# A change to a kernel

A Trainium2 kernel in raw Bass. Each change is traced through the code before it is run; then its result is given, and at the end why.

## The inputs

From the reference program:

~~~python
D_MODEL = 2048
BATCH = 1
SEQ = 256
DEPTH = 1
GRID_W = 64
D_MIX = D_MODEL
NH_A = 4
DH_A = D_MIX // 2 // NH_A
W_A = NH_A * DH_A
NH_B = 8
DH_B = (D_MIX - W_A) // NH_B
W_B = NH_B * DH_B
CHUNK = 64
WIN_ROWS_MAX = 8
WIN_COLS = 16
D_FF = ((8 * D_MODEL // 3 + 255) // 256) * 256
CONV_W = 3
N_MOD = 6
N_GATES = 4 * NH_A
IN_SIZES = (W_A, W_A, W_A, W_A, N_GATES, W_B, W_B, W_B)
IN_COLS = sum(IN_SIZES)
IN_SPLITS = tuple(int(s) for s in np.cumsum(IN_SIZES)[:-1])
EPS = 1e-6
DEPTH_2 = 2
N_MIXERS = 2
N_A = (DEPTH_2 + N_MIXERS - 1) // N_MIXERS
N_B = DEPTH_2 // N_MIXERS
NORM_EPS = 1e-6
SGU_BLOCK = 128
SGU_WIDTH = 2 * D_MODEL
SGU_GROUPS = 16
SGU_GROUP_DIM = SGU_WIDTH // SGU_GROUPS
MLA_HEADS = 16
Q_LORA_RANK = 448
KV_LORA_RANK = 512
QK_NOPE_DIM = 128
QK_ROPE_DIM = 64
V_HEAD_DIM = 128
MLA_WIDTH = MLA_HEADS * V_HEAD_DIM
ROPE_THETA = 10000.0
Q_BLOCK = 128
_drawn_inputs = setup_inputs
def setup_inputs(seed=0):
    out = dict(first_inputs(seed))
    for name, value in second_inputs(seed + 1).items():
        if name != "x":
            out[name + "_2"] = value
    return out
def setup_inputs(seed=0):
    import zlib
    import numpy as np
    out = dict(_drawn_inputs(seed))
    spreads = {}
    factors = {'g_norm1': 8.0,
     'g_head_a': 8.0,
     'rpb': 8.0,
     'g_norm2': 8.0,
     'conv_b': 8.0,
     'ada_b_2': 3.246,
     'post_g_2': 2.752,
     'sgu_norm_g_2': 6.012,
     'sgu_b_s_2': 5.077,
     'mla_q_norm_g_2': 8.0,
     'mla_kv_norm_g_2': 3.817}
    for name, (base, spread) in spreads.items():
        noise = np.random.default_rng([zlib.crc32(name.encode()), seed]).standard_normal(out[name].shape)
        drawn = base * np.exp(spread * noise) if base else spread * noise
        out[name] = __import__('jax').numpy.asarray(drawn.astype(out[name].dtype))
    for name, factor in factors.items():
        out[name] = (out[name] * factor).astype(out[name].dtype)
    return out
~~~

## The kernel

This version passes the check below. Parts that the changes do not touch are left out, as marked.

~~~python
from contextlib import ExitStack
import concourse.bass as bass
import numpy as np
from concourse import mybir
F32 = mybir.dt.float32
F32R = mybir.dt.float32r
ALU = mybir.AluOpType
ACT = mybir.ActivationFunctionType
AX = mybir.AxisListType
P = 128
D = 2048
KC = D // P
T = 256
# ... lines 14 to 23 left out
NH_A, DH_A = 4, 256
# ... lines 25 to 36 left out
SCALE_B = DH_B ** -0.5
# ... lines 38 to 64 left out
STAGE_OF = [(n, j) for n in STAGES for j in range(NPIECES[n])]
SH1, SC1, GA1, SH2, SC2, GA2, S0, C0, G0, S1, C1, G1 = range(12)
UNITS = 2
UCOLS = D // UNITS
APIECES = 16
APIECE = D // P // APIECES * UCOLS
QUARTERS = 4
QCOLS = D // QUARTERS
FIRST_PIECES = QUARTERS * KC
K_PE = [[3, 6, 9, 12], [3, 6, 9, 12], [3, 6, 9, 12], [3, 6, 9]]
FIRST_LOADS = [KC + 3, 2 * KC - 1, 2 * KC + 3]
K_DVE = [[k for k in range(KC) if k not in K_PE[q]] for q in range(QUARTERS)]
N_PE = [sum(len(K_PE[i]) for i in range(q)) for q in range(QUARTERS + 1)]
N_DVE = [sum(len(K_DVE[i]) for i in range(q)) for q in range(QUARTERS + 1)]
FIRST_SPLITS = [(1, 11), (2, 1), (2, 10)]
FIRST_USED = N_DVE[QUARTERS]
ADA_SPANS = [("ka", 4, 12, 18), ("va", 0, 8, 14), ("qb", 0, 16, 28), ("vb", 0, 14, 17), ("w_out", 0, 13, 19),
             ("w_up0", 0, 40, 32), ("w_down0", 0, 32, 18), ("w_up1", 0, 44, 36), ("w_down1", 0, 26, 10), ("sgu_v", 3, 29, 40),
             ("sgu_u", 0, 32, 24), ("sgu_z", 0, 32, 24), ("sgu_out", 0, 28, 24), ("lat", 0, 20, 16)]
ADA_AT, _p = {}, FIRST_PIECES
for _s, _j, _slots, _n in ADA_SPANS:
    for _i in range(_n):
        _at = PBASE[_s] + _j + _i * _slots // _n
        ADA_AT.setdefault(_at, []).append(_p)
        _p += 1
assert _p == 12 * UNITS * APIECES
FOLDS = [(GA1, 1), (SH2, 2), (GA2, 1), (S0, 2), (G0, 1), (S1, 2), (G1, 1)]
FOLD_UNITS = 6
# ... lines 93 to 98 stand in the diff
for _name, _cols in [("c", KC), ("c2", KC), ("bias", 12 * KC), ("g1", KC), ("ghead", 8), ("g2", KC),
                     ("conv", FC * 4), ("gfinal", KC), ("pre", 2 * KC), ("post", 2 * KC), ("gsgu", SC),
                     ("gq", 4), ("gkv", 4), ("bi", 1)]:
    PCOL[_name] = _n
    _n += _cols
NPAR = _n
PAIRS = KC // 2
NORMS = ["norm2", "final"]
ADDED = {n: (PAIRS - 1) * (i + 1) for i, n in enumerate(NORMS)}
SQUARED = {n: (PAIRS + 1) * (i + 1) for i, n in enumerate(NORMS)}
SUMS = {n: i + 1 for i, n in enumerate(["norm1", "norm2", "final", "finalg", "pre1", "kv", "q"])}
PRE0_SPLITS = {9: 3}
NORM_STEPS = {"norm2": 12, "pre0": 12, "pre1": 11}
GAP_SPLITS = {"norm2": ("w_up0", 2), "pre0": ("sgu_v", 2), "pre1": ("lat", 2)}
SPLIT_SOONER = [("w_up0", 0), ("lat", 0), ("sgu_v", 0), ("sgu_v", 1)]
H_NORMS = ["norm1", "norm2", "pre0", "pre1"]
A_STEPS = {("va", 7): ("scores", 0), ("qb", 1): ("mix", 0), ("qb", 3): ("norm", 0),
           ("qb", 4): ("scores", 1), ("qb", 6): ("mix", 1), ("kb", 0): ("norm", 1),
           ("kb", 1): ("scores", 2), ("kb", 3): ("mix", 2), ("kb", 5): ("norm", 2),
           ("kb", 6): ("scores", 3), ("vb", 0): ("mix", 3), ("vb", 2): ("norm", 3)}
A_SQUARES = {("qb", 2): 0, ("qb", 7): 1, ("kb", 4): 2, ("vb", 1): 3}
B_WAVES = {("vb", 3): 0, ("vb", 4): 1, ("vb", 5): 2, ("vb", 7): 3, ("oa", 0): 4, ("oa", 1): 5, ("oa", 2): 6, ("oa", 3): 7,
           ("oa", 4): 8, ("oa", 5): 9}
W_IN_PIECES = [(n, j) for n in W_IN for j in range(8)]
class Chain:
    def __init__(self, eng, sem):
        self.eng, self.sem, self.count = eng, sem, 0
    def link(self, ins):
        ins.then_inc(self.sem, 1)
        self.count += 1
        self.eng.wait_ge(self.sem, self.count)
def build(nc, a):
    with ExitStack() as ctx:
# ... lines 132 to 148 left out
        def sem(name):
            return ctx.enter_context(nc.semaphore(name))
# ... lines 151 to 170 left out
        mods = sb("mods", [P, 12 * KC])
        gain = sb("gain", [P, 5, KC])
# ... lines 173 to 179 left out
        nt = sb("nt", [P, 4, T])
# ... lines 181 to 226 left out
        pre_bufs = [nt[:, 0:2, :], nt[:, 2:4, :], ssq[:, :, :], sqt[:, :, :]]
# ... lines 228 to 244 left out
        hd = [work(f"hd{j}", [P, 1408], o) for j, o in enumerate((0, 6144, 13568, 14976))]
# ... lines 246 to 249 left out
        v_lat = [at_(f"v_lat{g}", [P, TT, WCOLS], o) for g, o in enumerate((o_h + 4096, o_h + 5120, o_h + 6144, o_ssq))]
        pt = [work(f"pt{j}", [P, 384], o) for j, o in enumerate((1408, 7552))] + \
             [at_(f"pt{j}", [P, 384], o_nt + 384 * (j - 2)) for j in (2, 3)]
        pm = [ctx.enter_context(nc.psum_tensor(f"pm{b}", [P, 512], F32)) for b in range(2)]
        px = [ctx.enter_context(nc.psum_tensor(f"px{b}", [P, 512], F32)) for b in range(4)]
# ... lines 255 to 349 left out
        y_ready = sem("y_ready")
        y_hi_ready = sem("y_hi_ready")
        y_lo_ready = sem("y_lo_ready")
        lat_sq = sem("lat_sq")
        lat_normed = sem("lat_normed")
        lat_hi_ready = sem("lat_hi_ready")
        lat_lo_ready = sem("lat_lo_ready")
        kr_rot = sem("kr_rot")
        kr_ready = sem("kr_ready")
        kr_twice = sem("kr_twice")
        kro_ready = sem("kro_ready")
        m_proj = sem("m_proj")
        m_qn = sem("m_qn")
        m_rope = sem("m_rope")
        m_scores = sem("m_scores")
        m_negmax = sem("m_negmax")
        m_exp = sem("m_exp")
        m_probs = sem("m_probs")
        m_pt = sem("m_pt")
        m_ptsb = sem("m_ptsb")
        m_num = sem("m_num")
        m_gated = sem("m_gated")
        m_hi = sem("m_hi")
        o_ready = sem("o_ready")
        y_sq = sem("y_sq")
        y_ms = sem("y_ms")
        y_std = sem("y_std")
        diag_ready = sem("diag_ready")
# ... lines 378 to 383 stand in the diff
        mixw_full = [sem(f"mixw_full{s}") for s in range(4)]
        bank_free = [sem(f"bank_free{b}") for b in range(3)]
        head_free = [sem(f"head_free{j}") for j in range(HBANKS)]
        def flat(ap):
            return ap.rearrange("p a b -> p (a b)")
        def pcol(name, c, rows=slice(0, P)):
            c = c + PCOL[name]
            return par[rows, c:c + 1] if isinstance(c, int) else par[rows, bass.ds(c, 1)]
        def pcols(name, n, c=0):
            return par[:, PCOL[name] + c:PCOL[name] + c + n]
        def mod(v, c):
            c = c + v * KC
            return mods[:, c:c + 1] if isinstance(c, int) else mods[:, bass.ds(c, 1)]
        def over(ap, n):
            return ap.unsqueeze(1).to_broadcast([ap.shape[0], n, ap.shape[1]])
        def halves(ap, n=2):
            return ap.rearrange("p (a b) -> p a b", a=n)
        def whole(ap):
            return ap.bitcast(F32)
        def both(ap):
            return lambda c: (ap[:, c, :], ap[:, c, 0:T])
        def piece(stage, j):
            return PBASE[stage] + j
        def done(stage, c):
            return PBASE[stage] + (c + 1) * COLUMNS[stage][1]
        def bank(stage, n):
            return ring[(UBASE[stage] + n) % 3]
        def freed(stage, n):
# ... lines 412 to 422 left out
        def first_used(p):
            q, k = divmod(p, KC)
            if k in K_PE[q]:
                return ada_rowed, N_PE[q] + K_PE[q].index(k) + 1
            return ada_used, N_DVE[q] + K_DVE[q].index(k) + 1
        def ada_used_by(p):
            return first_used(p) if p < FIRST_PIECES else (ada_used, p - FIRST_PIECES + FIRST_USED + 1)
        block = ctx.enter_context(nc.Block())
        @block.sync
        def _(sp):
            sp.dma_start(par[:, :], a["par"]).then_inc(const_in, 16)
            sp.dma_start(flat(x[:, :, :]), a["x"]).then_inc(x_in, 16)
            def load_piece(q):
                stage, j = STAGE_OF[q]
                if q >= SLOTS:
                    sp.wait_ge(piece_done, q - SLOTS + 1)
                src = a["w_in"][q] if stage in W_IN else a[stage][j]
                sp.dma_start(raw_(q, elems(q)), src).then_inc(slot_full[q % SLOTS], 16)
            for p in range(FIRST_PIECES):
                if p >= 8:
                    sp.wait_ge(*first_used(p - 8))
                sp.dma_start(first_buf(p), a["ada"][p]).then_inc(ada_full[p % 8], 16)
                if p == 7:
                    sp.dma_start(gw[:, :], a["gate_w"]).then_inc(mix_const_in, 16)
                    sp.dma_start(ident[:, :], a["ident"]).then_inc(ident_in, 16)
                if p in FIRST_LOADS:
                    load_piece(FIRST_LOADS.index(p))
            for q in range(len(FIRST_LOADS), TOTAL):
                load_piece(q)
                if q == len(FIRST_LOADS):
# ... lines 453 to 459 stand in the diff
        def _(pe):
            def fold_group(n):
                v, count = FOLDS[n]
                if n == 0:
                    pe.wait_ge(sel_in, 16)
                    pe.wait_ge(unit_taken, 2 * QUARTERS)
                else:
                    pe.wait_ge(fold_taken, n)
                pe.wait_ge(*ada_used_by((v + count) * UNITS * APIECES - 1))
                s = v * UNITS % FOLD_UNITS
                src = fold[:, s:s + count * UNITS, :].rearrange("p u (c j) -> p (u c) j", j=P // BLOCK)
                for j in range(P // BLOCK):
                    lo = P - BLOCK - BLOCK * j
                    mm = pe.matmul(pv[:, 0:count * KC], sel[:, lo:lo + P], src[:, :, j], start=(j == 0), stop=(j == 3))
                mm.then_inc(fold_summed, 1)
            def columns(stage, c, src, need=None, late=None, order=None):
                n = UBASE[stage] + c
                dst, kc, parts = ring[n % 3], 0, COLUMNS[stage][1]
                if n >= 3:
                    pe.wait_ge(bank_free[n % 3], n // 3)
                for part in range(parts):
                    q = piece(stage, c * parts + part)
                    count = elems(q) // P
                    if late is not None:
                        late()
                    pe.wait_ge(lo_ready, q + 1)
                    wh, wl = (halves(w(q, count * P), count) for w in (hi_, lo_))
                    for n_, k in enumerate(order or range(count)):
                        if need is not None and kc % 4 == 0:
# ... lines 489 to 560 left out
            def sum_squares(halves_):
# ... lines 562 to 565 left out
                for name, half in halves_:
                    pe.wait_ge(*((sqg_added, PAIRS - 1) if half else (sq_added, ADDED[name])))
# ... lines 568 to 571 left out
                for j in range(2):
                    for name, half in halves_:
                        pe.wait_ge(*((sqg_ready, PAIRS + j) if half else (sq_ready, SQUARED[name] - 1 + j)))
# ... lines 575 to 578 left out
            def keep_running(n):
                for _ in range(n):
                    pe.matmul(px[3][:, 0:T], ones[:, :], par[:, 0:T], start=True, stop=True)
            def h_needed(norm):
                return lambda kc: pe.wait_ge(h_ready, H_NORMS.index(norm) * KC + kc + 1)
# ... lines 584 to 589 left out
            for p in range(PAIRS):
                pe.wait_ge(x_sq, p + 1)
                for j in range(2):
                    mm = pe.matmul(pn[:, 0:T], ones[:, :], pre_bufs[p % 4][:, j, :], start=(p + j == 0), stop=(p + j == PAIRS))
                mm.then_inc(x_sq_taken if p < PAIRS - 1 else ss_ready, 1)
# ... lines 595 to 791 left out
            def pair_sum(p):
                buf = pre_bufs[p % 4]
                if p < PAIRS - 1:
                    pe.wait_ge(pre_added, p + 1)
                    pe.matmul(pn[:, 0:T], ones[:, :], buf[:, 0, :], start=(p == 0), stop=False).then_inc(pre_summed, 1)
                else:
                    pe.wait_ge(pre_sq, PAIRS)
# ... lines 799 to 813 left out
            for p in range(PAIRS):
# ... lines 815 to 820 left out
                mm.then_inc(y_turned, 1)
                if p >= 2:
                    pair_sum(p - 2)
            pair_sum(PAIRS - 2)
            pair_sum(PAIRS - 1)
            pe.wait_ge(x_ready, PAIRS)
# ... lines 827 to 914 left out
                if s >= 2:
                    transposes(s - 2)
                project(s, (3,))
            values(MH - 3)
            scores(MH - 1)
            for j in range(2):
                pe.wait_ge(head_free[j], MH // HBANKS)
            def last_heads(kc):
                if kc == 2:
                    transposes(MH - 2)
                if kc == 4:
                    values(MH - 2)
                if kc == 5:
                    transposes(MH - 1)
                if kc == 8:
                    values(MH - 1)
                pe.wait_ge(o_ready, kc + 1)
            for blk in range(TOKENS["mla_out"]):
                tokens("mla_out", blk, last_heads if blk == 0 else None)
            fold_group(6)
            def post1_turn(kc, tt):
                if kc == 12:
                    pe.wait_ge(*freed("mla_out", NUSES["mla_out"] - 2 + tt))
                return scaled_turn(px[kc // 2 % 4], y_tok, diag, kc, tt)
            for n in range(4, 6):
                pe.wait_ge(*freed("mla_out", n))
            pe.wait_ge(diag_ready, 3)
            for kc in range(8):
                post1_turn(kc, 0)
# ... lines 944 to 950 stand in the diff
                    mm = post1_turn(kc, 1)
                mm.then_inc(y_turned, 1)
        @block.scalar
        def _(act):
            chain = Chain(act, act_step)
            def split(q):
                if q >= HSLOTS:
                    act.wait_ge(piece_done, q - HSLOTS + 1)
                n = elems(q)
                act.wait_ge(slot_full[q % SLOTS], (q // SLOTS + 1) * 16)
                act.activation(hi_(q, n), raw_(q, n), ACT.Copy).then_inc(hi_ready, 1)
            def load_ada(p):
                act.wait_ge(*ada_used_by(p - ASLOTS if p >= FIRST_PIECES + ASLOTS else p - 8))
                act.dma_start(ada[:, p % ASLOTS, :], a["ada"][p]).then_inc(ada_full[p % ASLOTS], 16)
            def begin(stage, j=0, ahead=True):
                q = piece(stage, j)
                if ahead and q + AHEAD < TOTAL:
                    split(q + AHEAD)
                for p in ADA_AT.get(q - 1, ()):
                    if p + ASLOTS < 12 * UNITS * APIECES:
                        load_ada(p + ASLOTS)
            def first_half(stage, c, dst, src=None):
                act.wait_ge(piece_done, done(stage, c))
                act.activation(dst, bank(stage, c)[:, 0:T], ACT.Copy).then_inc(half_out, 1)
            def summed(stage, c):
                act.wait_ge(*freed(stage, c))
            def squares(name, p, src):
                if p:
                    act.wait_ge(sq_added, p + ADDED[name] - (PAIRS - 1))
                act.activation(flat(sqt[:, :, :]), src, ACT.Square).then_inc(sq_ready, 1)
# ... lines 981 to 987 left out
            def modulate(norm, shift, chunks=range(KC)):
                k = H_NORMS.index(norm)
                for kc in chunks:
# ... lines 991 to 993 left out
                    act.activation(h[:, kc, 0:T], nt[:, kc % 4, :], ACT.Identity, bias=mod(shift, kc)).then_inc(hh_ready, 1)
            act.wait_ge(const_in, 16)
            act.activation(flat(csil[:, :, :]), pcols("c", 2 * KC), ACT.Silu).then_inc(silu_c, 1)
            act.wait_ge(x_in, 16)
            for p in range(PAIRS):
# ... lines 999 to 1050 left out
            def b_wave(w):
                if 0 <= w - 1 < NH_B:
# ... lines 1053 to 1056 left out
                    act.activation(flat(pt_b[hd_ % 2][:, :, :]), px[hd_ % 4][:, :], ACT.Copy).then_inc(b_ptsb, 1)
# ... lines 1058 to 1070 left out
            for part, j in W_IN_PIECES:
# ... lines 1072 to 1077 left out
                if (part, j) == ("ka", 4):
                    act.wait_ge(unit_summed, 2 * QUARTERS)
                    act.dma_start(flat(bias_b[:, :, :]), a["bias_b"]).then_inc(bias_in, 16)
# ... lines 1081 to 1106 left out
                if (part, j) == ("qa", 0):
                    act.wait_ge(bcol_ready, 1)
                    act.activation(flat(bcol[:, 1, :, :]), flat(bcol[:, 1, :, :]), ACT.Exp).then_inc(ecol_ready, 1)
# ... lines 1110 to 1120 left out
            def x_pair(p):
                return flat(x[:, 2 * p:2 * p + 2, :])
# ... lines 1123 to 1143 left out
            def final_squares(p):
# ... lines 1145 to 1147 left out
                for j in range(2):
                    sg = act.activation(sqtg[:, j, :], x[:, 2 * p + j, :], ACT.Square, scale=pcol("gfinal", 2 * p + j))
                sg.then_inc(sqg_ready, 1)
            def last_final_squares(j):
                summed("w_down1", KC - 2 + j)
                last_square("final", j)
                if j == 0:
                    act.wait_ge(sqg_added, PAIRS - 1)
                act.activation(sqtg[:, j, :], x[:, KC - 2 + j, :], ACT.Square, scale=pcol("gfinal", KC - 2 + j)).then_inc(sqg_ready, 1)
            for half in range(2):
                up, down = f"w_up{half}", f"w_down{half}"
                for i in range(FH):
# ... lines 1160 to 1170 left out
                    act.activation(conv[:, k % 2, :], gpad[:, k % 2, 0:T], ACT.Identity, bias=pcol("conv", k * 4 + 3),
                                   scale=pcol("conv", k * 4)).then_inc(tap_ready, 1)
# ... lines 1173 to 1273 left out
            for p in range(PAIRS):
# ... lines 1275 to 1322 left out
                act.wait_ge(head_free[hn % HBANKS], hn // HBANKS + 1)
                act.activation(h[:, hn, 0:T], zo[:, hn, :], ACT.Copy).then_inc(m_hi, 1)
            def exponents(hn):
                j = hn % HBANKS
                act.wait_ge(m_negmax, hn + 1)
                for lo, tt in ((0, 0), (P, 1)):
                    keys = P * (tt + 1)
                    ex = act.activation(pr[j][:, lo:lo + keys], pr[j][:, lo:lo + keys], ACT.Exp, bias=small_m[j // 2][:, j % 2, 1, tt:tt + 1],
                                        accum_out=small_m[j // 2][:, j % 2, 2, tt:tt + 1])
                ex.then_inc(m_exp, 1)
            def turned(hn):
                j = hn % HBANKS
                act.wait_ge(m_pt, hn + 1)
                act.activation(pt[j][:, :], px[j][:, 0:3 * P], ACT.Copy).then_inc(m_ptsb, 1)
            for s in range(MH + 3):
                if 1 <= s <= MH:
                    projected(s - 1)
                if s < MH:
                    begin("heads", s)
                if s >= 3:
                    head_high(s - 3)
                if 1 <= s <= MH:
                    exponents(s - 1)
                if 2 <= s < MH + 2:
                    turned(s - 2)
                if s >= MH:
                    begin("mla_out", s - MH)
            act.activation(stat[0][:, 11:12], ones[:, 0:1], ACT.Sqrt)
            for blk in range(TOKENS["mla_out"]):
# ... lines 1352 to 1357 stand in the diff
            tt_ = dve.tensor_tensor
            ts_ = dve.tensor_scalar
            stt = dve.scalar_tensor_tensor
            def split(q):
                dve.wait_ge(hi_ready, q + 1)
                n = elems(q)
                tt_(lo_(q, n), raw_(q, n), whole(hi_(q, n)),
                    ALU.subtract).then_inc(lo_ready, 1)
            def add_ada(p):
                u, k = divmod(p, APIECES)
                cond, dst = 0 if u < 6 * UNITS else 1, acc[:, :]
                dve.wait_ge(ada_full[p % ASLOTS], p // ASLOTS * 16 + 16 - FIRST_PIECES // 8 * 16)
                w, c = ada[:, p % ASLOTS, :], csil[:, cond, k:k + 1]
                if k == 0:
                    ins = ts_(dst, w, c, None, ALU.mult)
                else:
                    ins = stt(dst, w, c, dst, ALU.mult, ALU.add)
                if k == APIECES - 1:
                    chain.link(ins)
                    turned = ada[:, p % ASLOTS, :]
                    chain.link(dve.transpose(turned, acc[:, :]))
                    ins = dve.tensor_reduce(fold[:, u % FOLD_UNITS, :], turned.rearrange("p (j b) -> p j b", b=BLOCK), AX.X, ALU.add)
                ins.then_inc(ada_used, 1)
                dve.wait_ge(*ada_used_by(p))
            def take_group(n):
                v, count = FOLDS[n]
                cols = slice(v * KC, (v + count) * KC)
                dve.wait_ge(fold_summed, n + 1)
                tt_(mods[:, cols], pv[:, 0:count * KC], par[:, PCOL["bias"] + v * KC:PCOL["bias"] + (v + count) * KC],
                    ALU.add).then_inc(fold_taken, 1)
                dve.wait_ge(fold_taken, n + 1)
            def take(q, v):
                dve.wait_ge(unit_summed, 2 * q + 2 - v)
                cols = slice(v * KC + 4 * q, v * KC + 4 * q + 4)
                tt_(mods[:, cols], unit_bank[v][:, 0:4], par[:, PCOL["bias"] + cols.start:PCOL["bias"] + cols.stop],
                    ALU.add).then_inc(unit_taken, 1)
# ... lines 1394 to 1402 left out
            def second_half(stage, c, dst):
                dve.wait_ge(half_out, halved(stage, c))
                tt_(dst, dst, bank(stage, c)[:, T:2 * T], ALU.add).then_inc(freed(stage, c)[0], 1)
            def first_piece(q, k):
# ... lines 1407 to 1409 left out
                if k == 0:
                    ins = ts_(dst, first_buf(p), c, None, ALU.mult)
                else:
                    dve.wait_ge(ada_used, N_DVE[q] + K_DVE[q].index(k))
                    ins = stt(dst, first_buf(p), c, dst, ALU.mult, ALU.add)
                ins.then_inc(ada_used, 1)
            def first_xn(q):
                take(q, 1)
                cols = slice(4 * q, 4 * q + 4)
                chain.link(stt(gain[:, 0, cols], mods[:, SC1 * KC + cols.start:SC1 * KC + cols.stop], 1.0, pcols("g1", 4, 4 * q),
                               ALU.add, ALU.mult))
                if q:
                    dve.wait_ge(h_ready, 4 * q)
                for kc in range(4 * q, 4 * q + 4):
                    stt(nt[:, kc % 4, :], x[:, kc, :], gain[:, 0, kc:kc + 1], rstd[:, :], ALU.mult, ALU.mult).then_inc(xn_ready, 1)
            def first_low(q):
                for kc in range(4 * q, 4 * q + 4):
                    dve.wait_ge(hh_ready, kc + 1)
                    stt(h[:, kc, T:2 * T], nt[:, kc % 4, :], mod(SH1, kc), whole(h[:, kc, 0:T]), ALU.add, ALU.subtract).then_inc(h_ready, 1)
            def clear_squares(*more):
                for buf in more:
                    dve.memset(flat(buf[:, :, :]), 0.0)
                chain.link(dve.memset(flat(ssq[:, :, :]), 0.0))
            def add_squares(name, p):
                dve.wait_ge(sq_ready, p + 1 + SQUARED[name] - (PAIRS + 1))
                tt_(ssq[:, :, :], ssq[:, :, :], sqt[:, :, :], ALU.add).then_inc(sq_added, 1)
            def rsqrt_mean(name, width, half=0, dst=rstd, src=pn):
                dve.wait_ge(ss_ready, SUMS[{"final": "finalg", "kv": "q"}.get(name, name)])
                ts_(rstd[:, :], src[:, half * T:(half + 1) * T], 1.0 / width, EPS, ALU.mult, ALU.add).then_inc(ms_ready, 1)
                dve.wait_ge(std_ready, SUMS[name])
                chain.link(dve.reciprocal(dst[:, :], rstd[:, :]))
            def modulation(norm, g, gc, scale):
                chain.link(stt(gain[:, H_NORMS.index(norm), :], mods[:, scale * KC:(scale + 1) * KC], 1.0, pcols(g, KC, gc),
                               ALU.add, ALU.mult))
            def normed(norm, shift):
                k = H_NORMS.index(norm)
                def xn(kc):
                    stt(nt[:, kc % 4, :], x[:, kc, :], gain[:, k, kc:kc + 1], rstd[:, :], ALU.mult, ALU.mult).then_inc(xn_ready, 1)
                for kc in range(3):
                    xn(kc)
                for kc in range(KC):
# ... lines 1451 to 1453 left out
                    stt(h[:, kc, T:2 * T], nt[:, kc % 4, :], mod(shift, kc), whole(h[:, kc, 0:T]), ALU.add, ALU.subtract).then_inc(h_ready, 1)
# ... lines 1455 to 1458 left out
            def residual(stage, c, gate):
                dve.wait_ge(piece_done, done(stage, c))
                xc, src = x[:, c, :], bank(stage, c)
                chain.link(stt(xc, src[:, 0:T], mod(gate, c), xc, ALU.mult, ALU.add))
                stt(xc, src[:, T:2 * T], mod(gate, c), xc, ALU.mult, ALU.add).then_inc(freed(stage, c)[0], 1)
# ... lines 1464 to 1466 left out
            for q in range(QUARTERS):
                for k in K_DVE[q]:
# ... lines 1469 to 1471 left out
                    if (q, k) == (0, 14):
                        dve.wait_ge(gw_hi_ready, 1)
                        tt_(gw_lo[:, :], gw[:, :], whole(gw_hi[:, :]), ALU.subtract).then_inc(gw_lo_ready, 1)
# ... lines 1475 to 1479 left out
                    if (q, k) in FIRST_SPLITS:
                        split(FIRST_SPLITS.index((q, k)))
# ... lines 1482 to 1485 left out
            def gate_step(n):
                if n == 0:
                    dve.wait_ge(gate_ps, 1)
                    chain.link(ts_(gates[G, 0, :], px[0][G, 0:T], pcol("bi", 0, G), None, ALU.add))
                    chain.link(ts_(gates[G, 1, :], px[0][64:GWIDE, 0:T], pcol("bi", 0, slice(64, GWIDE)), None, ALU.add))
                    stt(gates[G, 2, :], gates[G, 1, :], -1.0, gates[G, 1, :], ALU.mult, ALU.min).then_inc(gate_rows, 1)
                elif n == 1:
                    dve.wait_ge(gate_exp, 1)
                    chain.link(stt(gates[G, 1, :], gates[G, 1, :], 0.0, gates[G, 3, :], ALU.min, ALU.subtract))
                    for rows, step in ((slice(0, NH_A), 1), (slice(32, GROW), -1)):
                        chain.link(dve.tensor_tensor_scan(gates[rows, 4, ::step], ones[rows, 0:1].to_broadcast([NH_A, T]),
                                                          gates[rows, 1, ::step], 0.0, ALU.mult, ALU.add))
                    chain.link(tt_(gates[G, 5, :], gates[G, 0, :], gates[G, 4, :], ALU.subtract))
# ... lines 1499 to 1507 left out
            def a_head_scores(hd_):
# ... lines 1509 to 1513 left out
                for d in range(2):
                    tt_(halves(decay[:, d, :]), over(px[1 + d][:, 0:T], 2), halves(mask_a[:, d, :]), ALU.add).then_inc(a_arg, 1)
# ... lines 1516 to 1518 left out
            def a_head_mix(hd_):
# ... lines 1520 to 1525 left out
                chain.link(tt_(norm, den, norm, ALU.max))
                chain.link(dve.reciprocal(small_a[:, 0, :], small_a[:, 0, :]))
                for tc in range(TT):
                    ins = ts_(hf[:, tc, :], px[1][:, tc * DH_A:(tc + 1) * DH_A], small_a[:, 0, 2 * tc:2 * tc + 1], None, ALU.mult)
                chain.link(ins)
                for tc in range(TT):
                    ins = stt(hf[:, tc, :], px[2][:, tc * DH_A:(tc + 1) * DH_A], small_a[:, 0, 2 * tc + 1:2 * tc + 2], hf[:, tc, :],
                              ALU.mult, ALU.add)
                ins.then_inc(a_hf, 1)
            def a_head_mean(hd_):
                dve.wait_ge(a_sq, hd_ + 1)
                ts_(small_a[:, 2, 0:TT], small_a[:, 1, 0:TT], 1.0 / DH_A, EPS, ALU.mult, ALU.add).then_inc(a_ms, 1)
            def a_head_diagonal(hd_):
                dve.wait_ge(a_std, hd_ + 1)
                chain.link(dve.reciprocal(small_a[:, 3, 0:TT], small_a[:, 2, 0:TT]))
                for tc in range(TT):
                    ins = ts_(diag_a[:, tc, :], ident[:, :], small_a[:, 3, tc:tc + 1], None, ALU.mult)
                ins.then_inc(a_diag, 1)
            def a_head_norm(hd_):
                dve.wait_ge(a_turned, hd_ + 1)
                for ec in range(2):
                    ins = ts_(an[:, 2 * hd_ + ec, :], px[3][:, ec * T:(ec + 1) * T], pcol("ghead", 2 * hd_ + ec), None, ALU.mult)
                ins.then_inc(a_out, 1)
            bias_rows = flat(bias_b[:, :, :])
            def b_scale(hd_):
# ... lines 1551 to 1553 left out
                for tt in range(TT):
                    ins = ts_(s_b[j][:, tt, :], s_b[j][:, tt, :], small_b[:, j, 3, tt:tt + 1], None, ALU.mult)
                ins.then_inc(b_probs, 1)
            def b_arguments(hd_):
# ... lines 1558 to 1561 left out
                for tt in range(TT):
                    lo = hd_ * 6 * GRID_W + (2 - 2 * tt) * GRID_W
                    ins = stt(s_b[j][:, tt, :], px[hd_ % 4][:, tt * T:(tt + 1) * T], SCALE_B, bias_rows[:, lo:lo + T],
                              ALU.mult, ALU.add)
                chain.link(ins)
                chain.link(dve.tensor_reduce(small_b[:, j, 0, :], s_b[j][:, :, :], AX.X, ALU.max))
                ts_(small_b[:, j, 1, :], small_b[:, j, 0, :], -1.0, None, ALU.mult).then_inc(b_negmax, 1)
            def gated(p):
                dve.wait_ge(oa_gated, 2 * p + 2)
                pair = oa[:, 2 * p:2 * p + 2, :]
                tt_(pair, pair, an[:, 2 * p:2 * p + 2, :], ALU.mult).then_inc(a_gated, 1)
            def mix_low(dst, src, c, n):
                dve.wait_ge(mix_hi, n)
                tt_(dst[:, :, T:2 * T], src[:, c:c + 2, :], whole(dst[:, :, 0:T]), ALU.subtract).then_inc(mix_ready, 1)
            w_in_dst = {"ka": ka, "qa": qa, "oa": oa, "qb": qb, "kb": kb}
            for part, j in W_IN_PIECES:
# ... lines 1578 to 1588 left out
                if (part, j) == ("qa", 4):
                    dve.wait_ge(bias_in, 16)
                    dve.wait_ge(wmask_in, 16)
                    chain.link(tt_(bias_b[:, :, :], bias_b[:, :, :], over(wmask[:, :], NH_B * 6), ALU.add))
# ... lines 1593 to 1627 left out
            def gated_unit(up, i, k):
# ... lines 1629 to 1631 left out
                tt_(conv[:, k % 2, :], conv[:, k % 2, :], uu[:, k % 2, :], ALU.mult).then_inc(glu_ready, 1)
            def glu_low(k):
                dve.wait_ge(glu_hi_ready, k + 1)
                tt_(glu[:, k % FH, T:2 * T], conv[:, k % 2, :], whole(glu[:, k % FH, 0:T]), ALU.subtract).then_inc(glu_lo_ready, 1)
            def final_squares(p):
                dve.wait_ge(sqg_ready, p + 1)
                tt_(ssqg[:, :, :], ssqg[:, :, :], sqtg[:, :, :], ALU.add).then_inc(sqg_added, 1)
                add_squares("final", p)
            for half in range(2):
                up, down = f"w_up{half}", f"w_down{half}"
                for i in range(FH):
# ... lines 1643 to 1651 left out
                    chain.link(stt(conv[:, k % 2, :], gpad[:, k % 2, 1:T + 1], pcol("conv", k * 4 + 1), conv[:, k % 2, :], ALU.mult, ALU.add))
                    stt(conv[:, k % 2, :], gpad[:, k % 2, 2:T + 2], pcol("conv", k * 4 + 2), conv[:, k % 2, :], ALU.mult,
                        ALU.add).then_inc(conv_ready, 1)
# ... lines 1655 to 1669 left out
            k = H_NORMS.index("pre0")
            take_group(3)
            modulation("pre0", "pre", 0, C0)
            chain.link(tt_(gain[:, k, :], gain[:, k, :], pcols("gfinal", KC), ALU.mult))
            split(piece(*GAP_SPLITS["pre0"]))
            dve.wait_ge(ss_ready, SUMS["finalg"])
            chain.link(ts_(rs1[:, :], pn[:, 0:T], EPS / D, EPS * EPS, ALU.mult, ALU.add))
            stt(rstd[:, :], pn[:, T:2 * T], 1.0 / D, rs1[:, :], ALU.mult, ALU.add).then_inc(ms_ready, 1)
# ... lines 1678 to 1680 left out
            ts_(rs1[:, :], pn[:, 0:T], 1.0 / D, EPS, ALU.mult, ALU.add).then_inc(ms_ready, 1)
            dve.wait_ge(h_ready, 3 * KC)
            for s in range(4):
                ins = dve.memset(mixw[s][64:P, :, 0:64], 0.0)
            ins.then_inc(mix_zeroed, 1)
# ... lines 1686 to 1695 left out
            for tt in range(TT):
                chain.link(dve.tensor_reduce(stat[tt][:, 24:25], stat[tt][:, 0:8], AX.X, ALU.add))
                chain.link(ts_(stat[tt][:, 25:26], stat[tt][:, 24:25], -1.0 / SGU_W, None, ALU.mult))
                ts_(v_sgu[:, tt, :], v_sgu[:, tt, :], stat[tt][:, 25:26], None, ALU.add).then_inc(v_mean, 1)
            def mixed_group(g):
                dve.wait_ge(vm_ready, g + 1)
                bs = mixw[g // 2 % 4][:, g % 2, P:2 * P]
                for c in range(2):
                    ins = stt(halves(stmp[:, g % 2, c * T:(c + 1) * T]), halves(px[g % 4][:, c * T:(c + 1) * T]),
                              pcol("gsgu", 2 * g + c), over(bs, 2), ALU.mult, ALU.add)
                chain.link(ins)
                gg = gu[:, 2 * g:2 * g + 2, :]
                dve.wait_ge(gu_ready, 2 * g + 2)
                tt_(gg, gg, halves(stmp[:, g % 2, :]), ALU.mult).then_inc(vm_taken, 1)
            for c in range(SC):
                begin("sgu_u", c)
                second_half("sgu_u", c, gu[:, c, :])
                if c == 8:
                    dve.wait_ge(v_sq, 8)
                    for tt in range(TT):
                        chain.link(dve.tensor_reduce(stat[tt][:, 26:27], stat[tt][:, 16:24], AX.X, ALU.add))
                        ts_(stat[tt][:, 27:28], stat[tt][:, 26:27], 1.0 / SGU_W, EPS, ALU.mult, ALU.add).then_inc(v_var, 1)
# ... lines 1718 to 1728 left out
                    mixed_group(c - (SC - GROUPS))
            def y_product(c):
                dve.wait_ge(z_silu, c + 1)
                tt_(ztmp[:, c % 4, :], ztmp[:, c % 4, :], gu[:, c, :], ALU.mult).then_inc(y_ready, 1)
            def y_low(c):
                dve.wait_ge(y_hi_ready, c + 1)
                tt_(y[:, c, T:2 * T], ztmp[:, c % 4, :], whole(y[:, c, 0:T]), ALU.subtract).then_inc(y_lo_ready, 1)
            for c in range(SC):
                begin("sgu_z", c)
                if c >= 1:
                    y_product(c - 1)
                if c >= 2:
                    y_low(c - 2)
                second_half("sgu_z", c, ztmp[:, c % 4, :])
            def copy_out(stage, y_, n, first):
                dve.wait_ge(y_sq, first + n + 1)
                blk, tt = divmod(n, TT)
                dve.tensor_copy(y_[:, tt, blk * WCOLS:(blk + 1) * WCOLS], bank(stage, n)[:, :]).then_inc(freed(stage, n)[0], 1)
            def row_roots(stage, y_, dg, first):
                for tt in range(TT):
                    n = NUSES[stage] - TT + tt
                    dve.wait_ge(y_sq, first + n + 1)
                    chain.link(dve.tensor_reduce(stat[tt][:, 4:5], stat[tt][:, 0:4], AX.X, ALU.add))
                    ts_(stat[tt][:, 5:6], stat[tt][:, 4:5], 1.0 / D, EPS, ALU.mult, ALU.add).then_inc(y_ms, 1)
                    if tt == 0:
                        copy_out(stage, y_, n, first)
                    dve.wait_ge(y_std, first // 4 + tt + 1)
                    chain.link(dve.reciprocal(stat[tt][:, 7:8], stat[tt][:, 6:7]))
# ... lines 1757 to 1763 stand in the diff
                return ins
            def pair_added(p):
                dve.wait_ge(pre_sq, p + 1)
                buf = pre_bufs[p % 4]
                tt_(buf[:, 0, :], buf[:, 0, :], buf[:, 1, :], ALU.add).then_inc(pre_added, 1)
            for j in range(NPIECES["sgu_out"]):
                begin("sgu_out", j)
                if j == 0:
                    y_product(SC - 1)
                    y_low(SC - 2)
                    y_low(SC - 1)
                if j % 8 == 7 and j < 31:
                    for tt in range(TT):
                        copy_out("sgu_out", y0_tok, TT * (j // 8) + tt, 0)
            post_gain(0, G0)
            row_roots("sgu_out", y0_tok, diag0, 0)
            take_group(5)
            modulation("pre1", "pre", KC, C1)
            for p in range(PAIRS):
                dve.wait_ge(y_turned, p + 1)
                post_pair(p, px[1 + p % 3]).then_inc(x_ready, 1)
                if p:
                    pair_added(p - 1)
            split(piece(*GAP_SPLITS["pre1"]))
            rsqrt_mean("pre1", D)
            normed("pre1", S1)
            for c in range(8):
                begin("lat", c, ahead=("lat", c) not in SPLIT_SOONER)
                second_half("lat", c, lat[:, c, :])
            for c in range(MH):
                begin("mla_z", c)
                second_half("mla_z", c, zo[:, c, :])
                if c == 3:
                    rsqrt_mean("kv", KVR, 0, src=px[2])
                    for k in range(4):
                        ins = stt(lat[:, k, :], lat[:, k, :], pcol("gkv", k), rstd[:, :], ALU.mult, ALU.mult)
                    ins.then_inc(lat_normed, 1)
                    dve.wait_ge(lat_normed, 1)
                if c == 5:
                    rsqrt_mean("q", QR, 1, src=px[2])
                    for k in range(4):
                        rows = slice(0, P) if k < 3 else slice(64, P)
                        ins = stt(lat[rows, 4 + k, :], lat[rows, 4 + k, :], pcol("gq", k, rows), rstd[rows, :], ALU.mult, ALU.mult)
                    ins.then_inc(lat_normed, 1)
                    dve.wait_ge(lat_normed, 2)
                if c == 7:
                    for part in range(2):
                        k = slice(4 * part, 4 * part + 4)
                        dve.wait_ge(lat_hi_ready, part + 1)
                        tt_(lat_hl[:, k, T:2 * T], lat[:, k, :], whole(lat_hl[:, k, 0:T]), ALU.subtract).then_inc(lat_lo_ready, 1)
                if c == 11:
                    dve.wait_ge(kr_rot, 1)
                    tt_(krt, px[1][0:ROPE, 0:T], sin, ALU.mult)
                    chain.link(tt_(kr1, lat[0:ROPE, 7, :], cos, ALU.mult))
                    tt_(kr_sum, kr1, krt, ALU.add).then_inc(kr_ready, 1)
            for g in range(TOKENS["mla_v"]):
                begin("mla_v", g)
            def rope_products(hn):
                j = hn % HBANKS
                dve.wait_ge(m_qn, hn + 1)
                tt_(qr[j], bank_a[j][:, T:2 * T], turn, ALU.mult).then_inc(m_rope, 1)
            def head_out(hn):
                j = hn % HBANKS
                dve.wait_ge(m_num, hn + 1)
                tt_(zo[:, hn, :], zo[:, hn, :], bank_a[j][:, 0:T], ALU.mult).then_inc(head_free[j], 1)
            def head_low(hn):
                dve.wait_ge(m_hi, hn + 1)
                tt_(h[:, hn, T:2 * T], zo[:, hn, :], whole(h[:, hn, 0:T]), ALU.subtract).then_inc(o_ready, 1)
            def maxima(hn):
                j = hn % HBANKS
                dve.wait_ge(m_scores, hn + 1)
                chain.link(stt(pr[j], bank_a[j][:, 0:3 * P], SCALE_M, mask_m, ALU.mult, ALU.add))
# ... lines 1836 to 1838 left out
            def probabilities(hn):
                j = hn % HBANKS
                dve.wait_ge(m_exp, hn + 1)
                chain.link(dve.reciprocal(small_m[j // 2][:, j % 2, 3, :], small_m[j // 2][:, j % 2, 2, :]))
                for lo, tt in ((0, 0), (P, 1)):
                    keys = P * (tt + 1)
                    ins = ts_(pr[j][:, lo:lo + keys], pr[j][:, lo:lo + keys], small_m[j // 2][:, j % 2, 3, tt:tt + 1], None, ALU.mult)
                ins.then_inc(m_probs, 1)
            for s in range(MH + 3):
                if 1 <= s <= MH:
                    rope_products(s - 1)
                if s >= 3:
                    head_out(s - 3)
                if 1 <= s <= MH:
                    maxima(s - 1)
                if s < MH:
                    begin("heads", s)
                if 1 <= s <= MH:
                    probabilities(s - 1)
                if s >= 3:
                    head_low(s - 3)
                if s >= MH:
                    begin("mla_out", s - MH)
            blocks_out = TOKENS["mla_out"]
            for blk in range(blocks_out):
                for j in range(3 if blk == 0 else 0, 4):
                    begin("mla_out", 4 * blk + j)
                if blk < blocks_out - 1:
                    for tt in range(TT):
                        copy_out("mla_out", y_tok, TT * blk + tt, 8)
# ... lines 1869 to 1875 stand in the diff
    f = np.float32
    t = np.arange(T)
    mask_a = np.zeros((P, 2, TT, T), f)
    for sc in range(TT):
        s = (np.arange(P) + sc * P)[:, None]
        mask_a[:, 0, sc] = np.where(t[None] >= s, 0.0, NEG)
        mask_a[:, 1, sc] = np.where(t[None] <= s, 0.0, NEG)
    c = np.arange(GRID_W)
    lo = np.clip(c - WIN_COLS // 2, 0, GRID_W - WIN_COLS)[:, None]
    win = np.where((c[None] >= lo) & (c[None] < lo + WIN_COLS), 0.0, NEG).astype(f)
    cst = np.zeros((P, 1024), f)
    half = ROPE // 2
    inv = (f(10000.0) ** (-np.arange(0, ROPE, 2, dtype=f) / f(ROPE))).astype(f)
    ang = (t.astype(f)[:, None] * inv[None, :]).astype(f)
    cos, sin = np.cos(ang).T, np.sin(ang).T
    cst[:, 0:256] = np.concatenate([cos, cos, -sin, sin])
    q = np.arange(P)[:, None]
    cst[:, 256:384] = np.where(t[None, :P] // 64 <= q // 64, 0.0, NEG)
    cst[:, 384:640] = np.where(t[None] // 64 <= (q + P) // 64, 0.0, NEG)
    cst[0:ROPE, 640:896] = np.concatenate([sin, sin])
    for m in range(half):
        cst[m + half, 896 + m] = -1.0
        cst[m, 896 + m + half] = 1.0
    for m in range(P):
        cst[ROPE + m % ROPE, 896 + m] = 1.0
    sel = np.zeros((P, 2 * P - BLOCK), f)
    sel[np.arange(P), P - BLOCK + np.arange(P) % BLOCK] = 1.0
    return {"ident": np.eye(P, dtype=f), "sel": sel, "mask_a": mask_a.reshape(P, -1), "wmask": np.concatenate([win, win]), "mla_cst": cst}
# ... lines 1904 to 1913 left out
def lay_out(i):
# ... lines 1915 to 1932 left out
    put("post", columns_of(i["post_g_2"].reshape(-1)))
# ... lines 1934 to 1937 left out
    def gate_rows(v):
        out = np.zeros(v.shape[:-1] + (GWIDE,), f)
        for n, at in enumerate((0, 64, 32, 96)):
# ... lines 1941 to 2004 left out
~~~

## The check

Each version is built for the chip and then run in the instruction-level simulator with its race detector on. The run must end, and the outputs must be finite and agree with the reference within bounds. A version can fail by a data race, a semaphore race, a deadlock, NaN or inf, wrong values, a read of memory that it has not written, or a refusal by the build. The simulator fills memory that was never written with NaN and refuses most reads of bytes that still belong to an earlier tile.

## Change 1, to the kernel above

~~~diff
--- before.py
+++ after.py
@@ -93,6 +93,8 @@
 BLOCK = 32
 LINE = 16
 HSTEP = PIECE + 4 * LINE
+SHARED = (2, 5)
+OWN = [p for p in range(KC // 2) if p not in SHARED]
 CENTRED = {("w_out", 2), ("w_out", 3), ("w_up0", 6), ("w_up0", 7), ("w_down0", 1), ("w_up1", 10), ("w_up1", 11), ("w_down1", 1),
            ("mla_z", 3), ("mla_z", 4)}
 PCOL, _n = {}, 0
@@ -378,6 +380,9 @@
         y_turned = sem("y_turned")
         out_ready = sem("out_ready")
         out_done = sem("out_done")
+        post_gain_set = sem("post_gain_set")
+        shared_scaled = sem("shared_scaled")
+        shared_out = sem("shared_out")
         slot_full = [sem(f"slot_full{s}") for s in range(SLOTS)]
         ada_full = [sem(f"ada_full{s}") for s in range(2 * ASLOTS)]
         mix_zeroed = sem("mix_zeroed")
@@ -453,7 +458,7 @@
                     sp.dma_start(flat(mask_a[:, :, :]), a["mask_a"]).then_inc(mask_in, 16)
                     sp.dma_start(sel[:, :], a["sel"]).then_inc(sel_in, 16)
             for p in range(PAIRS):
-                sp.wait_ge(out_ready, p + 1)
+                sp.wait_ge(*((shared_out, SHARED.index(p) + 1) if p in SHARED else (out_ready, OWN.index(p) + 1)))
                 sp.dma_start(a["out"][:, 2 * p * T:2 * (p + 1) * T], flat(x[:, 2 * p:2 * p + 2, :])).then_inc(out_done, 16)
             sp.wait_ge(out_done, PAIRS * 16)
         @block.tensor
@@ -944,7 +949,7 @@
             pe.wait_ge(diag_ready, 4)
             for p in range(PAIRS):
                 if p >= 4:
-                    pe.wait_ge(out_ready, p - 3)
+                    pe.wait_ge(*((shared_scaled, SHARED.index(p - 4) + 1) if p - 4 in SHARED else (out_ready, OWN.index(p - 4) + 1)))
                 for kc in (2 * p, 2 * p + 1):
                     if p >= 4:
                         post1_turn(kc, 0)
@@ -1352,6 +1357,19 @@
                 for j in range(3 if blk == 0 else 0, 4):
                     begin("mla_out", 4 * blk + j)
                 row_squares("mla_out", sq_out, blk, 8)
+            act.wait_ge(post_gain_set, 2)
+            for i, p in enumerate(SHARED):
+                act.wait_ge(y_turned, PAIRS + p + 1)
+                for kc in (2 * p, 2 * p + 1):
+                    ins = act.activation(nt[:, 2 * i + kc % 2, :], px[p % 4][:, kc % 2 * T:(kc % 2 + 1) * T], ACT.Identity,
+                                         scale=gain[:, 4, kc:kc + 1])
+                ins.then_inc(shared_scaled, 1)
+        @block.gpsimd
+        def _(pool):
+            for i, p in enumerate(SHARED):
+                pool.wait_ge(shared_scaled, i + 1)
+                pair = flat(x[:, 2 * p:2 * p + 2, :])
+                pool.tensor_tensor(pair, pair, flat(nt[:, 2 * i:2 * i + 2, :]), ALU.add).then_inc(shared_out, 1)
         @block.vector
         def _(dve):
             chain = Chain(dve, dve_step)
@@ -1757,7 +1775,8 @@
                     ts_(dg[:, tt, :], ident[:, :], stat[tt][:, 7:8], None, ALU.mult).then_inc(diag_ready, 1)
                 copy_out(stage, y_, NUSES[stage] - 1, first)
             def post_gain(layer, gate):
-                chain.link(tt_(gain[:, 4, :], pcols("post", KC, layer * KC), mods[:, gate * KC:(gate + 1) * KC], ALU.mult))
+                tt_(gain[:, 4, :], pcols("post", KC, layer * KC), mods[:, gate * KC:(gate + 1) * KC], ALU.mult).then_inc(post_gain_set, 1)
+                dve.wait_ge(post_gain_set, layer + 1)
             def post_pair(p, bank_):
                 for kc in (2 * p, 2 * p + 1):
                     ins = stt(x[:, kc, :], bank_[:, kc % 2 * T:(kc % 2 + 1) * T], gain[:, 4, kc:kc + 1], x[:, kc, :], ALU.mult, ALU.add)
@@ -1869,7 +1888,7 @@
             row_roots("mla_out", y_tok, diag, 8)
             take_group(6)
             post_gain(1, G1)
-            for p in range(PAIRS):
+            for p in OWN:
                 dve.wait_ge(y_turned, PAIRS + p + 1)
                 post_pair(p, px[p % 4]).then_inc(out_ready, 1)
 def constants():
~~~

### Trace

1. The hunks in order.
   - Constants: `SHARED = (2, 5)`, `OWN = [0, 1, 3, 4, 6, 7]`, with KC = 16.
   - Three semaphores: `post_gain_set`, `shared_scaled`, `shared_out`.
   - SP: the wait before each output store of a pair of `x`.
   - PE: the wait before bank `px[p % 4]` is reused, for p >= 4.
   - ACT: a tail that reads `px[2]` and `px[1]` with `gain[:, 4, kc]` and writes `nt[:, 0:4, :]`.
   - Pool: a new block that adds `nt` pairs into `x`.
   - DVE `post_gain`: a named semaphore replaces the chain link.
   - DVE final loop: runs over `OWN` instead of all eight pairs.

2. Do the SP waits match the increments? DVE adds to `out_ready` once per pair of OWN, so pairs 0, 1, 3, 4, 6, 7 make it 1 to 6. SP waits in order: p=0 on 1, p=1 on 2, p=2 on `shared_out` 1, p=3 on `out_ready` 3, p=4 on 4, p=5 on `shared_out` 2, p=6 on 5, p=7 on 6. Each value is the one posted by that pair's writer. `out_done` still receives 8 increments of 16 and ends at 128 = `PAIRS * 16`.

3. The PE reuse waits. p=4 waits for `out_ready` 1 (pair 0, `px[0]`). p=5 waits for 2 (pair 1, `px[1]`). p=6 waits for `shared_scaled` 1 (pair 2, `px[2]`, now read by ACT). p=7 waits for `OWN.index(3) + 1` = 3 (pair 3, `px[3]`). Each wait names the engine that really drained the bank. Banks of pairs 4 to 7 are not reused in the printed tail.

4. Does ACT read the banks only after PE finished them? `act.wait_ge(y_turned, PAIRS + p + 1)` is 11 for p=2 and 14 for p=5. Layer 0 posts 8, and the last loop posts one per pair through `mm.then_inc(y_turned, 1)`, so 11 means pairs 0, 1, 2 of this layer. The semaphore is on the matmul itself, and the Trainium skill's TensorE page states that matmuls complete in program order, so the earlier writes of that pair have landed too. While ACT reads `px[2]`, PE can be in `px[3]`, `px[0]` or `px[1]`, and DVE in `px[0]`, `px[1]` or `px[3]`. For p=5, `px[1]` was drained by DVE at `out_ready` 2 before PE refilled it. No bank is shared by two engines at once.

5. `gain[:, 4, :]`. DVE writes layer 1's gains and posts `post_gain_set`; layer 0 brought it to 1, so 2 can come only from layer 1. DVE orders itself with `dve.wait_ge(post_gain_set, layer + 1)`, which replaces the removed link. `Chain.link` counts its own increments, so one link fewer shifts `dve_step` and its later waits together. Layer 0's readers of the gains are DVE's own `post_pair` calls, all signalled by `x_ready`, long before layer 1 overwrites them. ACT never reads the layer 0 gains.

6. Is `nt` free when ACT writes it? `pt[2]` and `pt[3]` lie at `o_nt` + 0 and + 384, so they cover floats 0 to 767 of the 1024 in `nt`. ACT writes floats 0 to 511 for pair 2 and 512 to 1023 for pair 5. So the overlap is real: does PE still need `pt`? The last readers are `values(MH - 2)` and `values(MH - 1)`, called from `last_heads` in block 0 of `mla_out`. They precede all the final turns on PE. ACT's wait for `y_turned` 11 follows them through in-order matmul completion. ACT wrote `pt` itself in `turned`, signalled by `m_ptsb` before PE read it.

7. Older uses of `nt`: `normed("pre1")` on DVE, whose products go through `h_ready` to PE, and the `pre_bufs` sums on PE. All come before the heads and before `post_gain(1, G1)`. Whether another tile such as `diag` or `sq_out` also lies at `o_nt` + 768 and on is in lines left out; the printed aliases show only `pt`. That remains unseen.

8. Pool operands. `pair` and the `nt` pair are SBUF, 128 partitions, 512 contiguous floats each; no PSUM is touched. An ADD with two tensors is an ordinary GPSIMD instruction. ACT's two activations per pair have one increment, on the second; the skill describes ScalarE as strict FIFO, and `exponents` signals its two activations in the same way. `pool.wait_ge(shared_scaled, i + 1)` covers both slots. The two Pool adds touch different partitions' data only in their own core's lanes and different bytes, so nothing passes between cores.

9. Is Pool's read and write of `x[:, 4:6]` and `x[:, 10:12]` ordered with earlier users? Layer 0's DVE writes post `x_ready`, which PE awaits at `PAIRS`. ACT's layer 1 squares precede its tail on the same engine, and DVE awaits them through `pre_sq`. DVE's reads in `normed` precede its `post_gain_set` 2, and their results travel by `h_ready`. Pool follows ACT, which follows that semaphore. In the final loop DVE touches only OWN chunks. SP stores the pair after `shared_out`.

10. Does the race between slots matter? Pool may read `nt[:, 0:2]` while ACT writes `nt[:, 2:4]`; the indices `2 * i + kc % 2` give 0, 1 then 2, 3, so they are disjoint.

11. Deadlock? ACT enters the tail after all `row_squares`, so the squares and roots that `row_roots` awaits have been issued; DVE then reaches `post_gain`. `fold_group(6)` stands before the turns on PE. PE posts y_turned 11 at p=2, before its own wait on `shared_scaled` at p=6. The second shared pair needs 14, posted at p=5, whose wait is only `out_ready` 2. DVE's waits for 15 and 16 follow once ACT has drained `px[2]`. No cycle forms.

12. Values. ACT forms `gain * px` through `ACT.Identity` with a [P, 1] scale, then Pool adds `x`; DVE formed `px * gain + x`. The same fp32 numbers result up to a rounding. Chunk `kc` uses columns `kc % 2 * T`, as `post_pair` does. An activation without bias already occurs, as in `final_squares`. ACT reading PSUM and writing SBUF in fp32 is legal.

13. Build matters: three more semaphores against the 256 on the core, of which some are reserved; the total cannot be formed from the visible lines. No new tile is allocated.

14. Weighing: no printed line leaves an access unordered or a count unmatched. The riskiest new access is ACT's write into `nt` over `pt[2]` and `pt[3]`, closed by `act.wait_ge(y_turned, PAIRS + p + 1)`. The residual doubt is an unseen tile in the upper part of `nt` or the semaphore total. The forecast is a pass.

Verdict before the run: it passes the check (chance of passing: 86 in 100).

### Result

The version passed the check. It also gave the right result on a Trainium2 chip.

## Why change 1 passed

A near version failed with a data race:

~~~text
PsumBankConflict: PSUM bank conflict (core 0): Activation READ(px2) and the earlier DVE READ(px2) both use PSUM bank 4, partitions 0-31, and nothing orders them: the earlier instruction is DVE instruction #2043 and engine Activation is only synchronized with DVE instructions through #2037.
[cut]
~~~

From that version to this one:

~~~diff
--- before.py
+++ after.py
@@ -1889,5 +1889,5 @@
             take_group(6)
             post_gain(1, G1)
-            for p in range(PAIRS):
+            for p in OWN:
                 dve.wait_ge(y_turned, PAIRS + p + 1)
                 post_pair(p, px[p % 4]).then_inc(out_ready, 1)
~~~

The likeliest break was two engines taking one PSUM bank. ACT's new tail reads `px[p % 4]` for p = 2 and 5, so `px[2]` and `px[1]`. Both it and DVE's final loop start a pair on `y_turned` at `PAIRS + p + 1`, which orders each reader after PE but not against the other.

What keeps them apart is `for p in OWN:`. DVE takes 0, 1, 3, 4, 6, 7, and each bank fill has one reader. Refills hold too: PE's p=6 waits for `shared_scaled` 1 before rewriting `px[2]`, and p=5 waits for `out_ready` 2 before `px[1]` passes from DVE's pair 1 to ACT's pair 5.

The near version kept `for p in range(PAIRS):`. DVE then also ran `post_pair` on pair 2, and the message names this clash: Activation READ(px2) against the earlier DVE READ(px2), ordered only through #2037 while the read is #2043. That the #2037 ordering came from `post_gain_set` is likely; the message does not say. The deciding rule stands in the message and in the Trainium skill's PSUM page: two engines may not use one bank and quadrant at once, reads against reads included. The kernel before the change had DVE as sole reader in this loop.

The trace in hindsight. Step 4 decided it, with step 3: "No bank is shared by two engines at once" follows from the OWN/SHARED split, and the reuse waits `out_ready` 1, 2, 3 and `shared_scaled` 1 recount correctly. Step 7 left open a tile in the upper part of `nt`, and step 13 the semaphore total; the pass shows that the build accepts the total and that the simulator saw no conflict on `nt`. The chip result shows a right output. Step 9's ordering through `pre_sq` and `h_ready` rests partly on left-out lines.

To carry over. When part of a drain loop moves to another engine, check that the old engine's loop skips exactly those PSUM banks' fills, because two readers waiting on the same producer semaphore are not ordered with each other. Then check that every reuse wait names the engine that now drains the bank.
